# A change to a kernel

A Trainium2 kernel in raw Bass. Each change is traced through the code before it is run; then its result is given, and at the end why.

## The inputs

From the reference program:

~~~python
D_MODEL = 1024
BATCH = 1
SEQ = 256
DEPTH = 2
DEC_BATCH = 1
DEC_SEQ = 64
PAST_LEN = 128
CHUNK = 64
PLE_DIM = 256
D_FF = 2816
EPS = 1e-6
GLA_HEADS = 4
GLA_DK = D_MODEL // 2 // GLA_HEADS
GLA_DV = D_MODEL // GLA_HEADS
GLA_RANK = 16
GLA_TAU = 16.0
SWA_HEADS = 16
SWA_KV_HEADS = 4
SWA_GROUP = SWA_HEADS // SWA_KV_HEADS
SWA_HD = D_MODEL // SWA_HEADS
WINDOW = 128
WIN_CHUNKS = WINDOW // CHUNK
SPLITS = (D_MODEL, D_MODEL,
          GLA_HEADS * GLA_DK, GLA_HEADS * GLA_DK, GLA_HEADS * GLA_DV, GLA_HEADS * GLA_DV, GLA_RANK,
          SWA_HEADS * SWA_HD, SWA_KV_HEADS * SWA_HD, SWA_KV_HEADS * SWA_HD)
D_IN = sum(SPLITS)
kernel_name = 'hybrid_gla_swa_sink_macaron_stream_step'
_drawn_inputs = setup_inputs
def setup_inputs(seed: int = 0) -> dict:
    key = jax.random.key(seed)
    ks = jax.random.split(key, 32)
    nrm = jax.random.normal
    D = D_MODEL
    win = min(WINDOW, PAST_LEN)
    def gain(k, width):
        return 1.0 + 0.02 * nrm(k, (DEPTH, width), jnp.float32)
    return {
        'x_prompt': nrm(ks[0], (BATCH, SEQ, D), jnp.float32),
        'x_sample': nrm(ks[1], (DEC_BATCH, DEC_SEQ, D), jnp.float32),
        'p_prompt': nrm(ks[2], (DEPTH, BATCH, SEQ, PLE_DIM), jnp.float32),
        'p_sample': nrm(ks[3], (DEPTH, DEC_BATCH, DEC_SEQ, PLE_DIM), jnp.float32),
        'cache_swa_k': nrm(ks[4], (DEPTH, DEC_BATCH, win, SWA_KV_HEADS, SWA_HD), jnp.float32),
        'cache_swa_v': nrm(ks[5], (DEPTH, DEC_BATCH, win, SWA_KV_HEADS, SWA_HD), jnp.float32),
        'state_gla': 0.5 * nrm(ks[6], (DEPTH, DEC_BATCH, GLA_HEADS, GLA_DK, GLA_DV), jnp.float32),
        'g_ffn1': gain(ks[7], D),
        'w_ffn1_up': nrm(ks[8], (DEPTH, D, 2 * D_FF), jnp.float32) * D ** -0.5,
        'w_ffn1_down': nrm(ks[9], (DEPTH, D_FF, D), jnp.float32) * D_FF ** -0.5,
        'g_mix': gain(ks[10], D),
        'w_in': nrm(ks[11], (DEPTH, D, D_IN), jnp.float32) * D ** -0.5,
        'w_gla_a2': nrm(ks[12], (DEPTH, GLA_RANK, GLA_HEADS * GLA_DK), jnp.float32) * GLA_RANK ** -0.5,
        'b_gla_a': 0.01 * nrm(ks[13], (DEPTH, GLA_HEADS * GLA_DK), jnp.float32),
        'g_gla': gain(ks[14], GLA_HEADS * GLA_DV),
        'swa_sinks': 0.5 * nrm(ks[15], (DEPTH, SWA_HEADS), jnp.float32),
        'w_out': nrm(ks[16], (DEPTH, D, D), jnp.float32) * D ** -0.5,
        'g_ffn2': gain(ks[17], D),
        'w_ffn2_up': nrm(ks[18], (DEPTH, D, 2 * D_FF), jnp.float32) * D ** -0.5,
        'w_ffn2_down': nrm(ks[19], (DEPTH, D_FF, D), jnp.float32) * D_FF ** -0.5,
        'g_ple': gain(ks[20], D),
        'w_ple_gate': nrm(ks[21], (DEPTH, D, D), jnp.float32) * D ** -0.5,
        'w_ple': nrm(ks[22], (DEPTH, PLE_DIM, D), jnp.float32) * PLE_DIM ** -0.5,
        'g_final': 1.0 + 0.02 * nrm(ks[23], (D,), jnp.float32),
    }
def setup_inputs(seed=0):
    import zlib
    import numpy as np
    out = dict(_drawn_inputs(seed))
    spreads = {}
    factors = {'g_ffn1': 4.087,
     'b_gla_a': 8.0,
     'g_gla': 29.828,
     'swa_sinks': 64.0,
     'g_ffn2': 5.87,
     'g_ple': 64.0,
     'g_final': 8.417}
    for name, (base, spread) in spreads.items():
        noise = np.random.default_rng([zlib.crc32(name.encode()), seed]).standard_normal(out[name].shape)
        drawn = base * np.exp(spread * noise) if base else spread * noise
        out[name] = __import__('jax').numpy.asarray(drawn.astype(out[name].dtype))
    for name, factor in factors.items():
        out[name] = (out[name] * factor).astype(out[name].dtype)
    return out
~~~

## The kernel

This version passes the check below. Parts that the changes do not touch are left out, as marked.

~~~python
from contextlib import ExitStack
import concourse.bass as bass
from concourse import mybir
P = 128
D = 1024
DEPTH = 2
DFF = 2816
T_PROMPT, T_SAMPLE = 256, 64
T = T_PROMPT + T_SAMPLE
KD_ = D // P
FF = DFF // P
COLS = 256
EPS = 1e-6
HEADS, DK, DV, RANK, TAU = 4, 128, 256, 16, 16.0
KVH, HD, CACHE = 4, 64, 128
PLE = 256
C_GA, C_GB, C_QA, C_KA, C_VA, C_RA, C_LR, C_QB, C_KB, C_VB = (
    0, 1024, 2048, 2560, 3072, 4096, 5120, 5136, 6160, 6416)
MIX = ([("rank", C_LR)] + [("ka", C_KA + COLS * i) for i in range(2)] + [("qa", C_QA + COLS * i) for i in range(2)]
       + [("va", C_VA + COLS * i) for i in range(4)] + [("kb", C_KB), ("vb", C_VB)]
       + [("qb", C_QB + COLS * i) for i in range(4)] + [("ga", C_GA + COLS * i) for i in range(4)]
       + [("ra", C_RA + COLS * i) for i in range(4)] + [("gb", C_GB + COLS * i) for i in range(4)])
KIND = [k for k, _ in MIX]
FIRST = {k: KIND.index(k) for k in set(KIND)}
PAIRS = FF // 2
PARTS = [(0, 6), (6, 6), (12, 5), (17, 5)]
U1 = 0
D1 = U1 + 2 * PAIRS
W_MIX = D1 + 4 * len(PARTS)
W_OUT = W_MIX + len(MIX)
U2 = W_OUT + 4
D2 = U2 + 2 * PAIRS
W_PLE = D2 + 4 * len(PARTS)
W_PG = W_PLE + 1
UNITS = W_PG + 4
RAW_SLOTS, SPLIT_SLOTS = 4, 2
assert UNITS % RAW_SLOTS == 0 and UNITS % SPLIT_SLOTS == 0
def kept_by(w):
    return sum(k not in ("rank", "kb", "ra") for k in KIND[:w + 1])
HALVES = [64, 32, 16, 8, 4, 2, 1]
N_CONSTS = 8 + 3 + 2 * (2 * len(HALVES) - 1)
G_FFN1, G_MIX, G_FFN2, G_PLE, G_GLA, B_DECAY, VECS = 0, 8, 16, 24, 32, 40, 44
class Event:
    def __init__(self, sem, per_layer, start=0):
        self.sem, self.per_layer, self.start = sem, per_layer, start
    def __call__(self, layer, n):
        return self.sem, layer * self.per_layer + (n + self.start)
def trunk_kernel(nc, xT, peT, kcT, vc, s0, vecs, g_final, sinks,
# ... lines 49 to 51 left out
    ALU, ACT, AX = mybir.AluOpType, mybir.ActivationFunctionType, mybir.AxisListType
# ... lines 53 to 61 left out
    with ctx:
        def sb(name, shape, dt=fp32):
            return ctx.enter_context(nc.sbuf_tensor(name, shape, dt))
# ... lines 65 to 69 left out
        u_lo = sb("u_lo", [P, KD_ * T + 64], f32r)
        sq_acc = sb("sq_acc", [P, 2, T])
        sq = sb("sq", [P, 2, T])
        root = sb("root", [P, T])
        scale = sb("scale", [P, T])
        wide = sb("wide", [P, 2, T])
        ones = sb("ones", [P, P])
        ident = sb("ident", [P, P])
# ... lines 78 to 81 left out
        gfin = sb("gfin", [P, KD_])
        nsink = sb("nsink", [P, DEPTH * 16])
        eps = sb("eps", [P, 1])
        row_max = sb("row_max_t", [P, 2, 3])
        shift = sb("shift_t", [P, 2, 3])
        sink_d = sb("sink_d", [P, 2, 3])
        sums = sb("sums_t", [P, 2, 3])
        den = sb("den_t", [P, 2, 3])
        last_decay = sb("last_decay", [P, HEADS, 2])
        with ExitStack() as ffn:
            def fb(name, shape, dt=fp32):
                return ffn.enter_context(nc.sbuf_tensor(name, shape, dt))
            h_hi = fb("h_hi", [P, FF, T], f32r)
            h_lo = fb("h_lo", [P, FF, T], f32r)
            gate = fb("gate", [P, 2, T])
            h_wide = fb("h_wide", [P, 2, T])
            pe_raw = fb("pe_raw", [P, 2, T])
            pe_hi = fb("pe_hi", [P, 2, T], f32r)
            pe_lo = fb("pe_lo", [P, 2, T], f32r)
            ple = fb("ple", [P, KD_, T])
        mix = ExitStack()
        with mix:
            def mb(name, shape, dt=fp32):
                return mix.enter_context(nc.sbuf_tensor(name, shape, dt))
            qk = mb("qk", [P, 2 * HEADS * T + 64])
            bo = mb("bo", [P, KD_ * T])
            span = mb("span", [P, HEADS * T])
            wk = mb("wk", [P, HEADS * T + 64 + 3 * 512])
            vg = mb("vg", [P, 3 * HEADS * DV])
            s_prompt = mb("s_prompt", [P, HEADS, DV])
            s_sample = mb("s_sample", [P, HEADS, DV])
            qs = mb("qs", [P, KD_, T])
            kd = mb("kd", [P, KVH, T + CACHE])
            vs = mb("vs", [P, 3, KVH * HD])
            vs_shift = mb("vs_shift", [P, 2, KVH * HD])
            vcache = mb("vcache", [P, KVH * HD])
        q_gla = qk[:, 0:HEADS * T].rearrange("p (h t) -> p h t", h=HEADS)
        k_gla = qk[:, HEADS * T:2 * HEADS * T].rearrange("p (h t) -> p h t", h=HEADS)
        k_flat = qk[:, HEADS * T:2 * HEADS * T + 64]
        gate_a = qk[:, 0:KD_ * T].rearrange("p (c t) -> p c t", c=KD_)
        cum = bo[:, 0:HEADS * T].rearrange("p (h t) -> p h t", h=HEADS)
        o_gla = bo[:, :].rearrange("p (c t) -> p c t", c=KD_)
        span_h = span[:, :].rearrange("p (h t) -> p h t", h=HEADS)
        pair_flat = wk[:, 0:HEADS * T + 64]
        pair = wk[:, 0:HEADS * T].rearrange("p (h t) -> p h t", h=HEADS)
        k_rows = wk[:, HEADS * T + 64:].rearrange("p (t c) -> p t c", t=3)
        rank = wk[0:RANK, HEADS * T + 64:HEADS * T + 64 + T]
        wa2 = wk[0:RANK, HEADS * T + 64 + T:HEADS * T + 64 + T + HEADS * DK]
        probs = wk[:, 0:1024].rearrange("p (e c) -> p e c", e=2)
        probs_t = wk[:, 1024:2048].rearrange("p (e c) -> p e c", e=2)
        v_gla = vg[:, :].rearrange("p (t c) -> p t c", t=3)
        gate_b = vg[:, 0:KD_ * T].rearrange("p (c t) -> p c t", c=KD_)
        sets = [ctx.enter_context(nc.psum_tensor(f"set{i}", [P, 2, 512], fp32)) for i in range(2)]
        aux = ctx.enter_context(nc.psum_tensor("aux", [P, 4, 512], fp32))
        def ev(name, per_layer, start=0):
            return Event(ctx.enter_context(nc.semaphore(name)), per_layer, start)
        raw_loaded = [ev(f"raw_loaded{i}", 16 * UNITS // RAW_SLOTS) for i in range(RAW_SLOTS)]
        high_done = ev("high_done", UNITS)
        split_done = ev("split_done", UNITS, RAW_SLOTS)
        products_done = ev("products_done", UNITS, SPLIT_SLOTS)
        x_ready = ev("x_ready", 16, 2)
        sq_ready = ev("sq_ready", 16, 4)
        acc_ready = ev("acc_ready", 8, 2)
        norm_sum = ev("norm_sum", 4)
        norm_root = ev("norm_root", 4)
        norm_scale = ev("norm_scale", 4)
        u_wide = ev("u_wide", 40)
        u_high = ev("u_high", 40)
        u_ready = ev("u_ready", 40)
        silu_done = ev("silu_done", 2 * PAIRS)
        h_full = ev("h_full", 2 * PAIRS)
        h_high = ev("h_high", 2 * PAIRS)
        h_ready = ev("h_ready", 2 * PAIRS)
        pe_loaded = ev("pe_loaded", 16)
        pe_high = ev("pe_high", 1)
        pe_ready = ev("pe_ready", 1)
        ple_done = ev("ple_done", 3)
        ple_kept = ev("ple_kept", 4)
        pg_gate = ev("pg_gate", 4)
        pg_prod = ev("pg_prod", 4)
        mix_loaded = ev("mix_loaded", 16 * 5)
        stored = ev("stored", 16 * 8)
        mix_kept = ev("mix_kept", kept_by(len(MIX) - 1))
        kb_kept = ev("kb_kept", 4)
        ra_read = ev("ra_read", 4)
        ra_gate = ev("ra_gate", 4)
        ra_tanh = ev("ra_tanh", 4)
        oa_gated = ev("oa_gated", 4)
        ob_gated = ev("ob_gated", 4)
        rank_kept = ev("rank_kept", 1)
        pads_cleared = ev("pads_cleared", 2)
        v_half = ev("v_half", 5)
        logits = ev("logits", 1)
        logit_full = ev("logit_full", HEADS)
        logit_floor = ev("logit_floor", 1)
        logit_abs = ev("logit_abs", 1)
        logit_exp = ev("logit_exp", 1)
        logit_log = ev("logit_log", 1)
        cum_done = ev("cum_done", 3 * HEADS)
        diag_done = ev("diag_done", 1)
        diag_kept = ev("diag_kept", 1)
        span_done = ev("span_done", 2 * len(HALVES))
        span_exp = ev("span_exp", len(HALVES))
        pair_done = ev("pair_done", 2 * len(HALVES))
        level_done = ev("level_done", len(HALVES))
        level_kept = ev("level_kept", 2 * len(HALVES))
        carry_exp = ev("carry_exp", 1)
        q_carried = ev("q_carried", 1)
        key_span = ev("key_span", 2)
        key_exp = ev("key_exp", 1)
        k_carried = ev("k_carried", 1)
        last_exp = ev("last_exp", 1)
        keys_turned = ev("keys_turned", 1)
        keys_kept = ev("keys_kept", 1)
        keys_tail = ev("keys_tail", 1)
        state_sum = ev("state_sum", 3)
        state_first = ev("state_first", 1)
        state_new = ev("state_new", 2 * HEADS)
        gla_out = ev("gla_out", 2)
        gla_kept = ev("gla_kept", 2)
        gla_sq = ev("gla_sq", 2)
        gla_sum = ev("gla_sum", 2)
        gla_root = ev("gla_root", 2)
        gla_scale = ev("gla_scale", 2)
        gla_norm = ev("gla_norm", 8)
        v_shifted = ev("v_shifted", 3)
        p_zeroed = ev("p_zeroed", 1)
        scores_done = ev("scores_done", 8)
        max_done = ev("max_done", 32)
        shift_done = ev("shift_done", 8)
        sink_diff = ev("sink_diff", 8)
        probs_done = ev("probs_done", 64)
        sink_exp = ev("sink_exp", 8)
        den_done = ev("den_done", 8)
        recip_done = ev("recip_done", 8)
        scaled = ev("scaled", 24)
        turned = ev("turned", 8)
        turned_kept = ev("turned_kept", 16)
        turned_odd = ev("turned_odd", 16)
        heads_out = ev("heads_out", 8)
        heads_kept = ev("heads_kept", 8)
        consts = ev("consts", 0)
        loaded = ev("loaded", 0)
# ... lines 225 to 232 left out
        def _(sp):
            def load(layer, v, src, n_k, cols, extra=0, ahead=None):
                slot = v % RAW_SLOTS
                sp.wait_ge(*split_done(layer, v + extra - (RAW_SLOTS - 1)))
                if ahead is not None:
                    ahead(layer)
                dst = raw[slot][:, 0:n_k * cols].rearrange("p (k c) -> p k c", k=n_k)
                sp.dma_start(dst, src).then_inc(raw_loaded[slot].sem, 16)
            def load_up(layer, first, w):
                with sp.Fori(0, PAIRS // 2) as i:
                    for j in range(4):
                        c0 = DFF * (j % 2) + COLS * (j // 2)
                        load(layer, first + j, w[layer, :, :, bass.ds(i * (2 * COLS) + c0, COLS)], KD_, COLS, i * 4)
                for j in range(2):
                    c0 = DFF * j + COLS * (PAIRS - 1)
                    load(layer, first + 2 * (PAIRS - 1) + j, w[layer, :, :, c0:c0 + COLS], KD_, COLS)
            def load_down(layer, first, w):
                with sp.Fori(0, 4) as g:
                    for j, (k0, n) in enumerate(PARTS):
                        load(layer, first + j, w[layer, :, k0:k0 + n, bass.ds(g * COLS, COLS)], n, COLS, g * 4)
            def copy(dst, src, event, *waits):
                for wait in waits:
                    sp.wait_ge(*wait)
                sp.dma_start(dst, src).then_inc(event.sem, 16)
            def store_keys(layer):
                copy(pk[layer], kd[0:HD, :, T_PROMPT - P:T_PROMPT], stored, kb_kept(layer, 4), mix_loaded(layer, 80))
                copy(sk[layer, :, :, 0:CACHE - T_SAMPLE], kd[0:HD, :, T + T_SAMPLE:], stored)
                copy(sk[layer, :, :, CACHE - T_SAMPLE:], kd[0:HD, :, T_PROMPT:T], stored)
# ... lines 261 to 300 left out
            def const(ins):
                count[0] += 1
                ins.then_inc(consts.sem, 1)
            def after_const():
                pool.wait_ge(consts.sem, count[0])
# ... lines 306 to 335 left out
        def _(act):
            def high(layer, v, size=2048, extra=0):
                act.wait_ge(*raw_loaded[v % RAW_SLOTS](layer, 16 * (v // RAW_SLOTS + 1) + extra * 4))
                act.wait_ge(*products_done(layer, v + extra - (SPLIT_SLOTS - 1)))
                act.activation(w_hi[v % SPLIT_SLOTS][:, 0:size], raw[v % RAW_SLOTS][:, 0:size], ACT.Copy).then_inc(high_done.sem, 1)
            def square(layer, n, g):
                act.wait_ge(*x_ready(layer, 4 * (n - 1) + g + 1))
                if g == 0:
                    act.wait_ge(*norm_sum(layer, n))
                elif g >= 2:
                    act.wait_ge(*acc_ready(layer, 2 * (n - 1) + g - 1))
                dst = sq_acc if g == 0 else sq
                act.activation(dst[:, :, :], x[:, 2 * g:2 * g + 2, :], ACT.Square).then_inc(sq_ready.sem, 1)
            def norm(layer, n):
                act.wait_ge(*norm_sum(layer, n + 1))
                act.activation(root[:, :], aux[:, 0, 0:T], ACT.Sqrt, scale=1.0 / D, bias=eps[:, 0:1]).then_inc(norm_root.sem, 1)
                u0 = 8 * (n if n < 2 else n + 1)
                for c in range(KD_):
                    act.wait_ge(*u_wide(layer, u0 + c + 1))
                    act.activation(u_hi[:, c * T:(c + 1) * T], wide[:, c % 2, :], ACT.Copy).then_inc(u_high.sem, 1)
            def silu(layer, n, k=0):
                act.wait_ge(*h_full(layer, n))
                act.activation(gate[:, :, :], sets[k][:, :, 0:T], ACT.Silu).then_inc(silu_done.sem, 1)
            def hidden_high(layer, n, pair_index):
                act.wait_ge(*h_full(layer, n + 1))
                act.activation(h_hi[:, bass.ds(pair_index * 2, 2), :], h_wide[:, :, :], ACT.Copy).then_inc(h_high.sem, 1)
            def ffn(layer, first, f):
                high(layer, first + 1)
                with act.Fori(0, (PAIRS - 1) // 2) as i:
                    for j in range(2):
                        v = first + 2 * (j + 1)
                        high(layer, v, extra=i * 4)
                        silu(layer, f * PAIRS + i * 2 + j)
                        high(layer, v + 1, extra=i * 4)
                        hidden_high(layer, f * PAIRS + i * 2 + j, i * 2 + j)
                down = first + 2 * PAIRS
                sizes = [n * COLS for _, n in PARTS]
                high(layer, down, sizes[0])
                silu(layer, f * PAIRS + PAIRS - 1)
                high(layer, down + 1, sizes[1])
                hidden_high(layer, f * PAIRS + PAIRS - 1, PAIRS - 1)
                high(layer, down + 2, sizes[2])
                high(layer, down + 3, sizes[3])
# ... lines 379 to 385 left out
            def keep(layer, w):
# ... lines 387 to 396 left out
                elif kind == "qa":
                    act.activation(q_gla[:, 2 * i:2 * i + 2, :], src[:, :, 0:T], ACT.Copy, scale=DK ** -0.5).then_inc(mix_kept.sem, 1)
                elif kind in ("va", "vb"):
                    dst = v_gla[:, :, i * COLS:(i + 1) * COLS] if kind == "va" else vs[:, :, :]
                    act.activation(dst[:, 0:2, :], src[:, 0, :].rearrange("p (t c) -> p t c", t=2), ACT.Copy).then_inc(v_half.sem, 1)
                    act.activation(dst[:, 2, :], src[:, 1, 0:COLS], ACT.Copy).then_inc(mix_kept.sem, 1)
                elif kind == "qb":
                    act.activation(qs[:, 2 * i:2 * i + 2, :], src[:, :, 0:T], ACT.Copy).then_inc(mix_kept.sem, 1)
                elif kind == "ga":
                    if i == 0:
                        act.wait_ge(*k_carried(layer, 1))
                    act.activation(gate_a[:, 2 * i:2 * i + 2, :], src[:, :, 0:T], ACT.Tanh, scale=0.5).then_inc(mix_kept.sem, 1)
                elif kind == "ra":
                    if i > 0:
                        act.wait_ge(*ra_gate(layer, i))
                    act.activation(sq[:, :, :], src[:, :, 0:T], ACT.Tanh, scale=0.5).then_inc(ra_tanh.sem, 1)
                elif kind == "gb":
                    if i == 0:
                        act.wait_ge(*state_sum(layer, 3))
                    act.activation(gate_b[:, 2 * i:2 * i + 2, :], src[:, :, 0:T], ACT.Tanh, scale=0.5).then_inc(mix_kept.sem, 1)
            def level_exp(layer, i):
                act.wait_ge(*span_done(layer, 2 * i + 2))
                n = T_PROMPT if HALVES[i] == 64 else T
                act.activation(span_h[:, :, 0:n], span_h[:, :, 0:n], ACT.Exp, scale=1.0 / TAU).then_inc(span_exp.sem, 1)
            def attend(layer, w):
                if w == 2:
                    act.wait_ge(*logit_full(layer, HEADS))
                    act.activation(pair[:, :, :], span_h[:, :, :], ACT.Abs).then_inc(logit_abs.sem, 1)
                    act.wait_ge(*logit_abs(layer, 1))
                    act.activation(pair[:, :, :], pair[:, :, :], ACT.Exp, scale=-1.0).then_inc(logit_exp.sem, 1)
                    act.wait_ge(*logit_exp(layer, 1))
                    act.activation(pair[:, :, :], pair[:, :, :], ACT.Ln, bias=1.0).then_inc(logit_log.sem, 1)
                if w == 4:
                    level_exp(layer, 0)
                if w == 5:
                    level_exp(layer, 1)
                if 7 <= w < 7 + len(HALVES) - 2:
                    level_exp(layer, w - 5)
                if w == 12:
                    act.wait_ge(*pair_done(layer, 2 * len(HALVES)))
                    act.activation(span_h[:, :, P:T], cum[:, :, P:T], ACT.Exp, scale=1.0 / TAU).then_inc(carry_exp.sem, 1)
                if w == 13:
                    act.wait_ge(*key_span(layer, 2))
                    act.activation(span[:, :], span[:, :], ACT.Exp, scale=1.0 / TAU).then_inc(key_exp.sem, 1)
                    act.activation(last_decay[:, :, :], cum[:, :, 255:T:64], ACT.Exp, scale=1.0 / TAU).then_inc(last_exp.sem, 1)
                if w == 14:
                    act.wait_ge(*keys_turned(layer, 1))
                    act.activation(k_rows[:, 0:2, :], aux[:, 0:2, :], ACT.Copy).then_inc(keys_kept.sem, 1)
                    act.wait_ge(*state_sum(layer, 1))
                    act.activation(s_prompt[:, :, :], aux[:, 0:2, :].rearrange("p b (h v) -> p (b h) v", h=2), ACT.Copy).then_inc(state_first.sem, 1)
                if w in (15, 16):
                    r = w - 15
                    act.wait_ge(*gla_kept(layer, r + 1))
                    act.activation(span_h[:, :, :], o_gla[:, 4 * r:4 * r + 4, :], ACT.Square).then_inc(gla_sq.sem, 1)
                    act.wait_ge(*gla_sum(layer, r + 1))
                    if r == 1:
                        act.wait_ge(*gla_norm(layer, 4))
                    act.activation(wide[:, :, :], aux[:, 2 * r:2 * r + 2, 0:T], ACT.Sqrt, scale=1.0 / DV, bias=eps[:, 0:1]).then_inc(gla_root.sem, 1)
                if 19 <= w <= 26:
                    c = w - 19
                    act.wait_ge(*turned(layer, c + 1))
                    if c > 0:
                        act.wait_ge(*heads_out(layer, c))
                    act.activation(probs_t[:, 0, 0:320], aux[:, 2, 0:320], ACT.Copy).then_inc(turned_kept.sem, 1)
                    act.activation(probs_t[0:64, 0, 320:512], aux[0:64, 2, 320:512], ACT.Copy).then_inc(turned_kept.sem, 1)
                if 18 <= w <= 25:
                    c = w - 18
                    act.wait_ge(*shift_done(layer, c + 1))
                    if c == 0:
                        act.wait_ge(*p_zeroed(layer, 1))
                    act.wait_ge(*recip_done(layer, c))
                    for e in range(2):
                        for lo, hi, c0, c1, col in ((0, 64, 0, 64, 0), (64, P, 0, P, 0), (0, P, 128, 320, 1), (0, 64, 320, 512, 2)):
                            act.activation(probs[lo:hi, e, c0:c1], aux[lo:hi, e, c0:c1], ACT.Exp, scale=HD ** -0.5,
                                           bias=shift[lo:hi, e, col:col + 1], accum_out=sums[lo:hi, e, col:col + 1]).then_inc(probs_done.sem, 1)
                    act.wait_ge(*sink_diff(layer, c + 1))
                    act.activation(sink_d[:, :, :], sink_d[:, :, :], ACT.Exp).then_inc(sink_exp.sem, 1)
            act.wait_ge(loaded.sem, 64)
            act.activation(sq_acc[:, :, :], x[:, 0:2, :], ACT.Square).then_inc(sq_ready.sem, 1)
            for g in range(1, 4):
                if g > 1:
                    act.wait_ge(acc_ready.sem, g - 1)
                act.activation(sq[:, :, :], x[:, 2 * g:2 * g + 2, :], ACT.Square).then_inc(sq_ready.sem, 1)
            act.wait_ge(consts.sem, N_CONSTS)
            with act.Fori(0, DEPTH) as layer:
                high(layer, U1)
                norm(layer, 0)
                ffn(layer, U1, 0)
                high(layer, W_MIX, KD_ * P)
                square(layer, 1, 3)
                norm(layer, 1)
                for w in range(len(MIX)):
                    if w >= 1:
                        keep(layer, w - 1)
                    high(layer, W_MIX + w + 1)
                    attend(layer, w)
                keep(layer, len(MIX) - 1)
                for c in range(KD_):
                    act.wait_ge(*u_wide(layer, 16 + c + 1))
                    act.activation(u_hi[:, c * T:(c + 1) * T], wide[:, c % 2, :], ACT.Copy).then_inc(u_high.sem, 1)
                for j in range(4):
                    high(layer, W_OUT + j + 1)
                    square(layer, 2, j)
                norm(layer, 2)
                act.wait_ge(*stored(layer, 128))
                ffn(layer, U2, 1)
                act.wait_ge(*pe_loaded(layer, 16))
                act.activation(pe_hi[:, :, :], pe_raw[:, :, :], ACT.Copy).then_inc(pe_high.sem, 1)
                high(layer, W_PLE)
                square(layer, 3, 3)
                high(layer, W_PG)
                for c in range(4):
                    if c < 3:
                        act.wait_ge(*ple_done(layer, c + 1))
                    else:
                        act.wait_ge(*products_done(layer, W_PLE + 1))
                    act.activation(ple[:, 2 * c:2 * c + 2, :], sets[c % 2][:, :, 0:T], ACT.Copy).then_inc(ple_kept.sem, 1)
                    if c == 1:
                        norm(layer, 3)
                for j in range(4):
                    if j < 3:
                        high(layer, W_PG + j + 1)
                    act.wait_ge(*products_done(layer, W_PG + j + 1))
                    if j > 0:
                        act.wait_ge(*x_ready(layer, 12 + j))
                    act.activation(gate[:, :, :], sets[j % 2][:, :, 0:T], ACT.Sigmoid).then_inc(pg_gate.sem, 1)
                    square(layer, 4, j)
            act.wait_ge(final_sum.sem, 1)
            act.activation(root[:, :], aux[:, 0, 0:T], ACT.Sqrt, scale=1.0 / D, bias=eps[:, 0:1]).then_inc(final_root.sem, 1)
        @block.vector
        def _(dve):
            def low(layer, v, size=2048, extra=0):
                dve.wait_ge(*high_done(layer, v + extra + 1))
                s = v % SPLIT_SLOTS
                dve.tensor_tensor(w_lo[s][:, 0:size], raw[v % RAW_SLOTS][:, 0:size],
                                  w_hi[s][:, 0:size].bitcast(fp32), ALU.subtract).then_inc(split_done.sem, 1)
            def residual(layer, n, g, last_unit, factor):
                dve.wait_ge(*products_done(layer, last_unit + 1))
                xs = x[:, 2 * g:2 * g + 2, :]
                dve.scalar_tensor_tensor(out=xs, in0=sets[g % 2][:, :, 0:T], scalar=factor, in1=xs,
                                         op0=ALU.mult, op1=ALU.add).then_inc(x_ready.sem, 1)
            def add_squares(layer, n, g):
                dve.wait_ge(*sq_ready(layer, 4 * (n - 1) + g + 1))
                if g == 2:
                    dve.wait_ge(*acc_ready(layer, 2 * (n - 1) + 1))
                dve.tensor_tensor(sq_acc[:, :, :], sq_acc[:, :, :], sq[:, :, :], ALU.add).then_inc(acc_ready.sem, 1)
            def norm(layer, n):
                gain = [G_FFN1, G_MIX, G_FFN2, G_PLE][n]
# ... lines 545 to 548 left out
                def widen(c):
                    if c >= 2:
                        dve.wait_ge(*u_ready(layer, u0 + c - 1))
                    dve.scalar_tensor_tensor(out=wide[:, c % 2, :], in0=x[:, c, :],
                                             scalar=vec[:, bass.ds(layer * VECS + gain + c, 1)], in1=scale[:, :],
                                             op0=ALU.mult, op1=ALU.mult).then_inc(u_wide.sem, 1)
                widen(0)
                for c in range(KD_):
# ... lines 557 to 559 left out
                    cols = slice(c * T, (c + 1) * T)
                    dve.tensor_tensor(u_lo[:, cols], wide[:, c % 2, :], u_hi[:, cols].bitcast(fp32), ALU.subtract).then_inc(u_ready.sem, 1)
            def hidden(layer, n, up_unit, extra=0):
                dve.wait_ge(*silu_done(layer, n + 1))
                dve.wait_ge(*products_done(layer, up_unit + extra + 1))
                dve.wait_ge(*h_ready(layer, n))
                dve.tensor_tensor(h_wide[:, :, :], gate[:, :, :], sets[1][:, :, 0:T], ALU.mult).then_inc(h_full.sem, 1)
            def hidden_low(layer, n, pair_index):
                dve.wait_ge(*h_high(layer, n + 1))
                dst = bass.ds(pair_index * 2, 2)
                dve.tensor_tensor(h_lo[:, dst, :], h_wide[:, :, :], h_hi[:, dst, :].bitcast(fp32), ALU.subtract).then_inc(h_ready.sem, 1)
            def ffn(layer, first, f):
                low(layer, first + 1)
                with dve.Fori(0, (PAIRS - 1) // 2) as i:
                    for j in range(2):
                        v = first + 2 * (j + 1)
                        low(layer, v, extra=i * 4)
                        hidden(layer, f * PAIRS + i * 2 + j, v - 1, i * 4)
                        low(layer, v + 1, extra=i * 4)
                        hidden_low(layer, f * PAIRS + i * 2 + j, i * 2 + j)
                down = first + 2 * PAIRS
                sizes = [n * COLS for _, n in PARTS]
                low(layer, down, sizes[0])
                hidden(layer, f * PAIRS + PAIRS - 1, down - 1)
                low(layer, down + 1, sizes[1])
                hidden_low(layer, f * PAIRS + PAIRS - 1, PAIRS - 1)
                low(layer, down + 2, sizes[2])
                low(layer, down + 3, sizes[3])
# ... lines 588 to 596 left out
            def level_span(layer, i):
                half = HALVES[i]
                n = T_PROMPT if half == 64 else T
                if i > 0:
                    dve.wait_ge(*pair_done(layer, 2 * i))
                b = cum[:, :, 0:n].rearrange("p h (b w r) -> p h b w r", w=2, r=half)
                s = span_h[:, :, 0:n].rearrange("p h (b w r) -> p h b w r", w=2, r=half)
                ref = b[:, :, :, 0, half - 1:half].broadcast_to([P, HEADS, n // (2 * half), half])
                dve.tensor_tensor(s[:, :, :, 1, :], b[:, :, :, 1, :], ref, ALU.subtract).then_inc(span_done.sem, 1)
                dve.tensor_tensor(s[:, :, :, 0, :], ref, b[:, :, :, 0, :], ALU.subtract).then_inc(span_done.sem, 1)
            def level_pair(layer, i):
                half = HALVES[i]
                n = T_PROMPT if half == 64 else T
                dve.wait_ge(*span_exp(layer, i + 1))
                if i > 0:
                    dve.wait_ge(*level_done(layer, i))
                if i > 1:
                    dve.wait_ge(*level_kept(layer, 2 * i - 2))
                for side, src in ((1, q_gla), (0, k_gla)):
                    def halves(t):
                        return t[:, :, 0:n].rearrange("p h (b w r) -> p h b w r", w=2, r=half)[:, :, :, side, :]
                    dve.tensor_tensor(halves(pair), halves(src), halves(span_h), ALU.mult).then_inc(pair_done.sem, 1)
            def level_keep(layer, i):
                half = HALVES[i]
                n = T_PROMPT if half == 64 else T
                for j in range(2):
                    out = sT[:, 2 * j:2 * j + 2, 0:n].rearrange("p h (b w r) -> p h b w r", w=2, r=half)[:, :, :, 1, :]
                    src = aux[:, 2 * (i % 2) + j, 0:n].rearrange("p (h b r) -> p h b r", h=2, r=half)
                    m = masks[:, i, 0:n // 2].bitcast(u16).rearrange("p (o b r) -> p o b r", o=1, r=half)
                    dve.copy_predicated(out, m.broadcast_to([P, 2, n // (2 * half), half]), src).then_inc(level_kept.sem, 1)
            def attend(layer, w):
# ... lines 628 to 677 left out
                if w in (15, 16):
# ... lines 679 to 684 left out
                    dve.wait_ge(*gla_root(layer, r + 1))
                    dve.reciprocal(wide[:, :, :], wide[:, :, :]).then_inc(gla_scale.sem, 1)
                    dve.wait_ge(*gla_scale(layer, r + 1))
                    for c in range(4):
                        o = o_gla[:, 4 * r + c, :]
                        dve.scalar_tensor_tensor(out=o, in0=o, scalar=vec[:, bass.ds(layer * VECS + G_GLA + 4 * r + c, 1)],
                                                 in1=wide[:, c // 2, :], op0=ALU.mult, op1=ALU.mult).then_inc(gla_norm.sem, 1)
                if w == 17:
                    for t, s in ((0, s_prompt), (1, s_sample)):
# ... lines 694 to 698 left out
                    dve.tensor_copy(vs_shift[0:64, 0, :], vs[64:P, 0, :]).then_inc(v_shifted.sem, 1)
                    dve.tensor_copy(vs_shift[64:P, 0, :], vs[0:64, 1, :]).then_inc(v_shifted.sem, 1)
                    dve.tensor_copy(vs_shift[0:64, 1, :], vs[64:P, 1, :]).then_inc(v_shifted.sem, 1)
                    dve.memset(probs[0:64, :, 64:P], 0.0).then_inc(p_zeroed.sem, 1)
                if 19 <= w <= 26:
                    c = w - 19
                    dve.wait_ge(*turned(layer, c + 1))
                    if c > 0:
                        dve.wait_ge(*heads_out(layer, c))
                    dve.tensor_copy(probs_t[:, 1, 0:320], aux[:, 3, 0:320]).then_inc(turned_odd.sem, 1)
                    dve.tensor_copy(probs_t[0:64, 1, 320:512], aux[0:64, 3, 320:512]).then_inc(turned_odd.sem, 1)
                if 18 <= w <= 25:
                    c = w - 18
                    dve.wait_ge(*scores_done(layer, c + 1))
                    for lo, hi, c0, c1, col in ((0, 64, 0, 64, 0), (64, P, 0, P, 0), (0, P, 128, 320, 1), (0, 64, 320, 512, 2)):
                        dve.tensor_reduce(row_max[lo:hi, :, col:col + 1], aux[lo:hi, 0:2, c0:c1], AX.X, ALU.max).then_inc(max_done.sem, 1)
                    dve.wait_ge(*max_done(layer, 4 * c + 4))
                    if c > 0:
                        dve.wait_ge(*probs_done(layer, 8 * c))
                    minus_sink = nsink[:, bass.ds(layer * 16 + 2 * c, 2)].rearrange("p (e o) -> p e o", o=1).broadcast_to([P, 2, 3])
                    dve.scalar_tensor_tensor(out=shift[:, :, :], in0=row_max[:, :, :], scalar=-HD ** -0.5, in1=minus_sink,
                                             op0=ALU.mult, op1=ALU.min).then_inc(shift_done.sem, 1)
                    dve.wait_ge(*shift_done(layer, c + 1))
                    dve.tensor_tensor(sink_d[:, :, :], shift[:, :, :], minus_sink, ALU.subtract).then_inc(sink_diff.sem, 1)
                    dve.wait_ge(*probs_done(layer, 8 * c + 8))
                    dve.wait_ge(*sink_exp(layer, c + 1))
                    dve.tensor_tensor(den[:, :, :], sums[:, :, :], sink_d[:, :, :], ALU.add).then_inc(den_done.sem, 1)
                    dve.wait_ge(*den_done(layer, c + 1))
                    dve.reciprocal(den[:, :, :], den[:, :, :]).then_inc(recip_done.sem, 1)
                    dve.wait_ge(*recip_done(layer, c + 1))
                    for lo, hi, c0, c1, col in ((0, P, 0, P, 0), (0, P, 128, 320, 1), (0, 64, 320, 512, 2)):
                        pr = probs[lo:hi, :, c0:c1]
                        dve.tensor_tensor(pr, pr, den[lo:hi, :, col:col + 1].broadcast_to([hi - lo, 2, c1 - c0]), ALU.mult).then_inc(scaled.sem, 1)
                if 19 <= w <= 26:
                    c = w - 19
                    dve.wait_ge(*heads_out(layer, c + 1))
                    dve.tensor_copy(qs[:, c, :], aux[:, 2, 0:T]).then_inc(heads_kept.sem, 1)
            def keep(layer, w):
                kind = KIND[w]
                i = w - FIRST[kind]
                src = sets[(w - 1) % 2]
                if kind == "kb":
                    dve.wait_ge(*products_done(layer, W_MIX + w + 1))
                    for odd in range(2):
                        for dst in range(2):
                            dve.tensor_copy(kd[64 * dst:64 * dst + 64, odd:KVH:2, 0:T],
                                            src[64 * odd:64 * odd + 64, :, 0:T]).then_inc(kb_kept.sem, 1)
                elif kind == "ra":
                    dve.wait_ge(*ra_tanh(layer, i + 1))
                    dve.scalar_tensor_tensor(out=sq[:, :, :], in0=sq[:, :, :], scalar=1.0, in1=src[:, :, 0:T],
                                             op0=ALU.add, op1=ALU.mult).then_inc(ra_read.sem, 1)
                    dve.wait_ge(*ra_read(layer, i + 1))
                    g = gate_a[:, 2 * i:2 * i + 2, :]
                    dve.scalar_tensor_tensor(out=g, in0=g, scalar=1.0, in1=sq[:, :, :], op0=ALU.add, op1=ALU.mult).then_inc(ra_gate.sem, 1)
                    dve.wait_ge(*ra_gate(layer, i + 1))
                    dve.wait_ge(*gla_norm(layer, 8))
                    o = o_gla[:, 2 * i:2 * i + 2, :]
                    dve.scalar_tensor_tensor(out=o, in0=o, scalar=0.25, in1=g, op0=ALU.mult, op1=ALU.mult).then_inc(oa_gated.sem, 1)
                elif kind == "gb":
                    dve.wait_ge(*mix_kept(layer, kept_by(w)))
                    dve.wait_ge(*heads_kept(layer, 2 * i + 2))
                    g = gate_b[:, 2 * i:2 * i + 2, :]
                    dve.scalar_tensor_tensor(out=g, in0=g, scalar=1.0, in1=qs[:, 2 * i:2 * i + 2, :],
                                             op0=ALU.add, op1=ALU.mult).then_inc(ob_gated.sem, 1)
            dve.wait_ge(loaded.sem, 64)
            dve.memset(u_hi[:, KD_ * T:].bitcast(fp32), 0.0).then_inc(vec_init.sem, 1)
            dve.memset(u_lo[:, KD_ * T:].bitcast(fp32), 0.0).then_inc(vec_init.sem, 1)
            dve.memset(scale[:, 0:1], 0.0).then_inc(split_done.sem, RAW_SLOTS)
            dve.memset(root[:, 0:1], 0.0).then_inc(products_done.sem, SPLIT_SLOTS)
            dve.memset(wide[:, 0, 0:1], 0.0).then_inc(x_ready.sem, 2)
            dve.tensor_scalar(nsink[:, :], nsink[:, :], -1.0, None, ALU.mult).then_inc(vec_init.sem, 1)
            dve.wait_ge(vec_init.sem, 3)
            for g in (1, 2):
                dve.wait_ge(sq_ready.sem, g + 1)
                if g == 2:
                    dve.wait_ge(acc_ready.sem, 1)
                dve.tensor_tensor(sq_acc[:, :, :], sq_acc[:, :, :], sq[:, :, :], ALU.add).then_inc(acc_ready.sem, 1)
            dve.wait_ge(consts.sem, N_CONSTS)
            with dve.Fori(0, DEPTH) as layer:
                low(layer, U1)
                norm(layer, 0)
                ffn(layer, U1, 0)
                low(layer, W_MIX, KD_ * P)
                residual(layer, 1, 3, W_MIX - 1, 0.5)
                norm(layer, 1)
                for w in range(len(MIX)):
                    if w >= 1:
                        keep(layer, w - 1)
                    if w == 6:
                        dve.wait_ge(*diag_done(layer, 1))
                    low(layer, W_MIX + w + 1)
                    attend(layer, w)
                keep(layer, len(MIX) - 1)
                dve.wait_ge(*oa_gated(layer, 4))
                dve.wait_ge(*ob_gated(layer, 4))
                dve.wait_ge(*products_done(layer, W_OUT))
                def merge(c):
                    if c >= 2:
                        dve.wait_ge(*u_ready(layer, 16 + c - 1))
                    dve.scalar_tensor_tensor(out=wide[:, c % 2, :], in0=gate_b[:, c, :], scalar=0.5, in1=o_gla[:, c, :],
                                             op0=ALU.mult, op1=ALU.add).then_inc(u_wide.sem, 1)
                merge(0)
                for c in range(KD_):
                    if c + 1 < KD_:
                        merge(c + 1)
                    dve.wait_ge(*u_high(layer, 16 + c + 1))
                    cols = slice(c * T, (c + 1) * T)
                    dve.tensor_tensor(u_lo[:, cols], wide[:, c % 2, :], u_hi[:, cols].bitcast(fp32), ALU.subtract).then_inc(u_ready.sem, 1)
                for j in range(4):
                    low(layer, W_OUT + j + 1)
                    residual(layer, 2, j, W_OUT + j, 1.0)
                    if j in (2, 3):
                        add_squares(layer, 2, j - 1)
                norm(layer, 2)
                dve.wait_ge(*stored(layer, 128))
                ffn(layer, U2, 1)
                dve.wait_ge(*pe_high(layer, 1))
                dve.tensor_tensor(pe_lo[:, :, :], pe_raw[:, :, :], pe_hi[:, :, :].bitcast(fp32), ALU.subtract).then_inc(pe_ready.sem, 1)
                low(layer, W_PLE)
                residual(layer, 3, 3, W_PLE - 1, 0.5)
                low(layer, W_PG)
                norm(layer, 3)
                for j in range(4):
                    if j < 3:
                        low(layer, W_PG + j + 1)
                    dve.wait_ge(*pg_gate(layer, j + 1))
                    dve.wait_ge(*ple_kept(layer, j + 1))
                    e = ple[:, 2 * j:2 * j + 2, :]
                    dve.tensor_tensor(e, e, gate[:, :, :], ALU.mult).then_inc(pg_prod.sem, 1)
                    dve.wait_ge(*pg_prod(layer, j + 1))
                    xs = x[:, 2 * j:2 * j + 2, :]
                    dve.tensor_tensor(xs, xs, e, ALU.add).then_inc(x_ready.sem, 1)
                    if j in (2, 3):
                        add_squares(layer, 4, j - 1)
            dve.wait_ge(final_root.sem, 1)
            dve.reciprocal(scale[:, :], root[:, :]).then_inc(final_scale.sem, 1)
            dve.wait_ge(final_scale.sem, 1)
            for c in range(KD_):
                dve.scalar_tensor_tensor(out=x[:, c, :], in0=x[:, c, :], scalar=gfin[:, c:c + 1], in1=scale[:, :],
                                         op0=ALU.mult, op1=ALU.mult).then_inc(y_done.sem, 1)
        @block.tensor
        def _(pe):
            def product(out, lhs_hi, lhs_lo, rhs_hi, rhs_lo, start, stop, weights_move=False):
                pe.matmul(out, lhs_hi, rhs_hi, start=start, stop=False)
                pe.matmul(out, lhs_hi, rhs_lo, start=False, stop=False)
                return pe.matmul(out, lhs_lo, rhs_hi, start=False, stop=stop)
# ... lines 845 to 857 left out
            def unit_by_token(layer, v, dst, middle=None):
                pe.wait_ge(*split_done(layer, v + 1))
                s = v % SPLIT_SLOTS
                for t in range(3):
                    if middle is not None and t == 1:
                        middle()
                    out = dst[:, 0, t * COLS:(t + 1) * COLS] if t < 2 else dst[:, 1, 0:COLS]
                    for k in range(KD_):
                        tok = slice(k * T + t * P, k * T + (t + 1) * P)
                        w = slice(k * COLS, (k + 1) * COLS)
                        mm = product(out, u_hi[:, tok], u_lo[:, tok], w_hi[s][:, w], w_lo[s][:, w], k == 0, k == KD_ - 1)
                mm.then_inc(products_done.sem, 1)
            def u_of(t):
                return lambda k: t[:, k * T:(k + 1) * T]
            def into(n):
                return lambda m: sets[n][:, m, 0:T]
            def sum_squares(sem_wait_acc, sem_wait_sq, done):
                pe.wait_ge(*sem_wait_acc)
                for m in range(2):
                    pe.matmul(aux[:, 0, 0:T], ones[:, :], sq_acc[:, m, :], start=m == 0, stop=False)
                pe.wait_ge(*sem_wait_sq)
                for m in range(2):
                    mm = pe.matmul(aux[:, 0, 0:T], ones[:, :], sq[:, m, :], start=False, stop=m == 1)
                mm.then_inc(done.sem, 1)
            def norm(layer, n):
                sum_squares(acc_ready(layer, 2 * n), sq_ready(layer, 4 * n), norm_sum)
            def fresh_u(layer, n):
                return lambda k: pe.wait_ge(*u_ready(layer, 8 * n + k + 1))
            def ffn(layer, first, f, n_u):
                for j in range(2):
                    unit(layer, first + j, into(j), u_of(u_hi), u_of(u_lo), before=fresh_u(layer, n_u) if j == 0 else None)
                with pe.Fori(1, PAIRS) as p:
                    pe.wait_ge(*silu_done(layer, f * PAIRS + p))
                    unit(layer, first, into(0), u_of(u_hi), u_of(u_lo), extra=p * 2)
                    pe.wait_ge(*h_full(layer, f * PAIRS + p))
                    unit(layer, first + 1, into(1), u_of(u_hi), u_of(u_lo), extra=p * 2)
                down = first + 2 * PAIRS
                n = 1 if f == 0 else 3
                with pe.Fori(0, 2) as i:
                    for b in range(2):
                        pe.wait_ge(*h_ready(layer, f * PAIRS + PAIRS - 1))
                        pe.wait_ge(*(silu_done if b == 0 else h_full)(layer, (f + 1) * PAIRS))
                        pe.wait_ge(*x_ready(layer, 4 * (n - 1) + i * 2 + b - 1))
                        for q, (k0, cnt) in enumerate(PARTS):
                            if q == 3:
                                pe.wait_ge(*h_ready(layer, (f + 1) * PAIRS))
                            unit(layer, down + 4 * b + q, into(b), lambda k: h_hi[:, k0 + k, :], lambda k: h_lo[:, k0 + k, :],
                                 n_k=cnt, first=q == 0, last=q == 3, extra=i * 8)
            def wait_kept(layer, w):
                kind = KIND[w]
                if kind == "kb":
                    pe.wait_ge(*kb_kept(layer, 4))
                elif kind == "ra":
                    pe.wait_ge(*ra_read(layer, w - FIRST["ra"] + 1))
                else:
                    pe.wait_ge(*mix_kept(layer, kept_by(w)))
# ... lines 914 to 959 left out
            def state_products(layer, t, bank):
                rows = T_SAMPLE if t == 2 else P
                for h in range(HEADS):
                    mm = pe.matmul(aux[:, bank + h // 2, (h % 2) * DV:(h % 2 + 1) * DV], k_rows[0:rows, t, h * DK:(h + 1) * DK],
                                   v_gla[0:rows, t, h * DV:(h + 1) * DV], start=True, stop=True)
                mm.then_inc(state_sum.sem, 1)
            def gla_products(layer, r):
                for n in range(4):
                    h, c0 = 2 * r + n // 2, (n % 2) * P
                    v = h * DV + c0
                    out = aux[:, n, :]
                    pe.matmul(out[:, 0:P], v_gla[:, 0, v:v + P], sT[:, h, 0:P], start=True, stop=True)
                    pe.matmul(out[:, P:2 * P], v_gla[:, 1, v:v + P], sT[:, h, P:2 * P], start=True, stop=False)
                    pe.matmul(out[:, P:2 * P], s_prompt[:, h, c0:c0 + P], pair[:, h, P:2 * P], start=False, stop=True)
                    pe.matmul(out[:, 2 * P:T], v_gla[0:64, 2, v:v + P], sT[0:64, h, 2 * P:T], start=True, stop=False)
                    mm = pe.matmul(out[:, 2 * P:T], s_sample[:, h, c0:c0 + P], pair[:, h, 2 * P:T], start=False, stop=True)
                mm.then_inc(gla_out.sem, 1)
            def gla_sums(layer, r):
                pe.wait_ge(*gla_kept(layer, r + 1))
                pe.wait_ge(*gla_sq(layer, r + 1))
                for n in range(2):
                    for c in range(2):
                        mm = pe.matmul(aux[:, 2 * r + n, 0:T], ones[:, :], span_h[:, 2 * n + c, :], start=c == 0, stop=c == 1)
                mm.then_inc(gla_sum.sem, 1)
            def within(layer, w):
                if w == 14:
                    pe.wait_ge(*keys_kept(layer, 1))
                    state_products(layer, 0, 0)
                if w in (15, 16):
                    gla_sums(layer, w - 15)
                if w == 17:
                    pe.wait_ge(*gla_root(layer, 2))
                    state_products(layer, 2, 2)
                if 19 <= w <= 26:
                    heads(layer, w - 19)
# ... lines 995 to 1095 left out
def kernel(**inputs):
# ... lines 1097 to 1100 left out
    def chunks(v):
        return np.moveaxis(v.reshape(*v.shape[:-1], -1, P), -1, -2)
    def columns(prompt, sample):
        both = np.concatenate([prompt, sample], axis=-2)
        return np.moveaxis(chunks(both), -3, -1)
# ... lines 1106 to 1123 left out
    for name, v in ins.items():
        v = np.ascontiguousarray(v)
        arrays[name] = v
        aps.append(nc.dram_tensor(name, v.shape, mybir.dt.from_np(v.dtype), kind="ExternalInput").ap())
    for name, shape in outs.items():
        aps.append(nc.dram_tensor(name, shape, mybir.dt.float32, kind="ExternalOutput").ap())
# ... lines 1130 to 1139 left out
~~~

## The check

Each version is built for the chip and then run in the instruction-level simulator with its race detector on. The run must end, and the outputs must be finite and agree with the reference within bounds. A version can fail by a data race, a semaphore race, a deadlock, NaN or inf, wrong values, a read of memory that it has not written, or a refusal by the build. The simulator fills memory that was never written with NaN and refuses most reads of bytes that still belong to an earlier tile.

## Change 1, to the kernel above

~~~diff
--- before.py
+++ after.py
@@ -149,9 +149,9 @@
         u_high = ev("u_high", 40)
         u_ready = ev("u_ready", 40)
         silu_done = ev("silu_done", 2 * PAIRS)
-        h_full = ev("h_full", 2 * PAIRS)
+        h_full = ev("h_full", 2 * PAIRS, 1)
         h_high = ev("h_high", 2 * PAIRS)
-        h_ready = ev("h_ready", 2 * PAIRS)
+        h_ready = ev("h_ready", 2 * PAIRS, 1)
         pe_loaded = ev("pe_loaded", 16)
         pe_high = ev("pe_high", 1)
         pe_ready = ev("pe_ready", 1)
@@ -464,7 +464,8 @@
                     act.wait_ge(*shift_done(layer, c + 1))
                     if c == 0:
                         act.wait_ge(*p_zeroed(layer, 1))
-                    act.wait_ge(*recip_done(layer, c))
+                    if c > 0:
+                        act.wait_ge(*recip_done(layer, c))
                     for e in range(2):
                         for lo, hi, c0, c1, col in ((0, 64, 0, 64, 0), (64, P, 0, P, 0), (0, P, 128, 320, 1), (0, 64, 320, 512, 2)):
                             act.activation(probs[lo:hi, e, c0:c1], aux[lo:hi, e, c0:c1], ACT.Exp, scale=HD ** -0.5,
@@ -766,6 +767,8 @@
             dve.memset(scale[:, 0:1], 0.0).then_inc(split_done.sem, RAW_SLOTS)
             dve.memset(root[:, 0:1], 0.0).then_inc(products_done.sem, SPLIT_SLOTS)
             dve.memset(wide[:, 0, 0:1], 0.0).then_inc(x_ready.sem, 2)
+            dve.memset(wide[:, 0, 1:2], 0.0).then_inc(h_full.sem, 1)
+            dve.memset(wide[:, 0, 2:3], 0.0).then_inc(h_ready.sem, 1)
             dve.tensor_scalar(nsink[:, :], nsink[:, :], -1.0, None, ALU.mult).then_inc(vec_init.sem, 1)
             dve.wait_ge(vec_init.sem, 3)
             for g in (1, 2):
~~~

### Trace

1. The diff, hunk by hunk.
 - `h_full` and `h_ready` gain `start=1`, so each wait target rises by one.
 - ACT's `recip_done(layer, c)` wait in `attend` is now issued only for c > 0. It stood before the writes of `probs`, `sums` and `sink_d`.
 - DVE gains two one-column memsets, `wide[:, 0, 1:2]` (increments `h_full` by 1) and `wide[:, 0, 2:3]` (increments `h_ready` by 1).

2. Arithmetic of `h_full`. `Event.__call__` returns `layer * per_layer + (n + start)`, now 22·layer + n + 1. The printed increments are the new memset and `hidden`, which runs once per pair. PAIRS = 11 and there are two FFNs, so each layer adds 22. After hidden number n of layer L the value is 1 + 22L + n + 1, and the target `h_full(L, n + 1)` is the same number. Layer 0, n=0: `silu` waits for 1, met by the memset; `hidden_high` waits for 2, met by the first `hidden`. Middle, n=10: `silu` waits for 11, which is the memset plus ten hiddens. Second FFN of layer 0, n=11: target 12, after eleven hiddens. Layer 1, n=0: target 23 = 1 + 22. Last, `h_full(1, 22)` = 45, the final value.

3. Does any wait bypass the shift? PE uses `h_full(layer, f * PAIRS + p)` in its loop and `(silu_done if b == 0 else h_full)(layer, (f + 1) * PAIRS)` in the down product. Both go through `Event`. For p=1 the target is 2, meaning hidden 0 has read `sets[1]` before `unit(layer, first + 1, into(1), ...)` overwrites it. The protection has the strength it had before. `silu_done` has no new start and no new increment, so the selected event stays consistent.

4. `h_ready`. `hidden_low` increments it 22 times per layer. DVE's `dve.wait_ge(*h_ready(layer, n))` at layer 0, n=0 has target 1, supplied by a memset earlier in its own stream. At n=1 it is 2, after the first `hidden_low`, which is issued earlier than hidden 1. PE's `h_ready(layer, 10)` asks for 11 and `h_ready(layer, 11)` asks for 12, reached after the eleventh `hidden_low`. For f=1 in layer 1 the last target is 45, equal to 1 + 44. No target exceeds the supply.

5. Could the start increments make a cycle? DVE issues them after `dve.wait_ge(loaded.sem, 64)` alone. ACT also waits for `loaded` 64 at its head, and its first `h_full` wait comes much later, in `ffn`. No new increment depends on ACT or PE.

6. Could different increments meet one wait? All printed increments of each semaphore are on DVE. The Trainium skill's PSUM page describes the Vector queue as strict FIFO. Hidden 0 additionally waits for `silu_done(0, 1)`, which ACT raises only after its own target-1 wait. For `h_ready`, `hidden_low` waits for `h_high`, which follows `h_full` 2, itself behind DVE's `h_ready` 1 wait. Thus the first wait is ordered before the second increment in both cases.

7. Do the memsets collide with users of `wide`? Columns 1 and 2 are distinct from column 0 of the old memset, and none of the three overlap. The operands are fp32 SBUF writes on VectorE, which are legal. The next writer is `widen(0)`, also DVE. Between them stand `dve.wait_ge(vec_init.sem, 3)`, whose third increment is on `tensor_scalar` queued after both memsets, and `consts`. ACT reads `wide` only after `u_wide`, raised by the full-width `widen`. Zeros in columns 1 and 2 are overwritten before any reader.

8. What did the removed wait order? For layer 0, c=0 its target was 0, so nothing. For layer 1, c=0 it was 8: all layer 0 reciprocals. The concern is ACT overwriting `sums` while DVE still reads the layer 0, c=7 values. ACT still waits for `shift_done(1, 1)` = 9. DVE raises that in layer 1, after it waited in layer 0 for `den_done(0, 8)` and `recip_done(0, 8)`. The read of `sums` and `sink_d` is therefore complete by an observed semaphore.

9. `probs` at layer 1, c=0: ACT also waits for `p_zeroed(1, 1)` = 2, raised by DVE in layer 1 long after the layer 0 `scaled` writes. PE's reads of layer 0 `probs` were followed by `turned(0, 8)`, which ACT itself waited for at w=26. For c=1..7 the wait is unchanged: targets 1..7 in layer 0 and 9..15 in layer 1.

10. Parts of `ffn`, `attend`, `norm` and `unit` are left out, so an unseen raw use of `.sem` cannot be excluded; every printed wait on the shifted events uses the call form.

11. Weighing: targets and supplies rise together, the start values come unconditionally, and the dropped wait is implied by `shift_done`. The riskiest new access is ACT's first write of `sums` and `probs` in layer 1, closed by `act.wait_ge(*shift_done(layer, c + 1))` behind DVE's own `recip_done` wait. The version is forecast to pass.

Verdict before the run: it passes the check (chance of passing: 96 in 100).

### Result

The version passed the check.

## Why change 1 passed

A near version failed with a data race:

~~~text
RaceCondition: Single-core race (core 0)
WRITE(sq_acc) without proper synchronization with prior op WRITE(sq_acc) which is DVE instruction #6, but this WRITE is only synchronized with DVE instructions through #0.
Prior Instruction I-1912 : DVE Memset out=[dt.float32@sq_acc_set:[[640, 128], [1, 1]]] mode=Const constant=0  update:S[h_full]++1
Current Instruction I-723 : ACT Activation wait:S[loaded]>=64 out=[dt.float32@sq_acc_set:[[640, 128], [1, 640]]] in=[dt.float32@x_set:[[2560, 128], [1, 640]], 0, 1, 0] func=ActivationFunctionType.Square  update:S[sq_ready]++1
~~~

From that version to this one:

~~~diff
--- before.py
+++ after.py
@@ -768,6 +768,6 @@
             dve.memset(root[:, 0:1], 0.0).then_inc(products_done.sem, SPLIT_SLOTS)
             dve.memset(wide[:, 0, 0:1], 0.0).then_inc(x_ready.sem, 2)
-            dve.memset(sq_acc[:, 0, 0:1], 0.0).then_inc(h_full.sem, 1)
-            dve.memset(sq[:, 0, 0:1], 0.0).then_inc(h_ready.sem, 1)
+            dve.memset(wide[:, 0, 1:2], 0.0).then_inc(h_full.sem, 1)
+            dve.memset(wide[:, 0, 2:3], 0.0).then_inc(h_ready.sem, 1)
             dve.tensor_scalar(nsink[:, :], nsink[:, :], -1.0, None, ALU.mult).then_inc(vec_init.sem, 1)
             dve.wait_ge(vec_init.sem, 3)
~~~

The change could most easily have broken at the memory chosen for the two start memsets. ACT begins with `act.wait_ge(loaded.sem, 64)` and then writes `sq_acc`, so nothing orders it behind DVE's opening memsets. In the near version, `dve.memset(sq_acc[:, 0, 0:1], 0.0)` carried the `h_full` increment. The message pairs that memset, I-1912, with ACT's Square, I-723, which waits only for `loaded`. The neighbouring `sq` memset likely had the same exposure, but the message does not name it.

Here both memsets write `wide`, in columns 1 and 2. In the printed lines the next write of `wide` comes from DVE's own `widen(0)`, behind `dve.wait_ge(vec_init.sem, 3)`. ACT first reads `wide` after `act.wait_ge(*u_wide(layer, u0 + c + 1))`. That wait keeps ACT behind the memsets.

The counts hold because `start` and supply both rise by one: the last targets are 22 + 22 + 1 = 45, and the supply is 1 + 44. Dropping the c = 0 `recip_done` wait is safe because `shift_done(1, 1)` comes after DVE's layer 0 `recip_done` wait.

The rule, from the message and the code: a dummy write that carries a start increment needs bytes whose first user on another engine is ordered behind it, for example by a wait for its own increment or for that of a later compute instruction of the same engine.

On a chip. No chip run of this version is shown, and a pass in the simulator leaves that open.

The trace in hindsight. The forecast was right. Step 7 decided it: it followed columns 1 and 2 of `wide` to `widen` and to ACT's `u_wide` wait. Steps 2 to 4 recount correctly, with 45 as the last value of each shifted event, and steps 8 and 9 correctly replace the dropped wait by `shift_done` 9 and `p_zeroed` 2. Step 11 ranks ACT's layer 1 writes as riskiest, while the near run shows the home of the memsets was at least as delicate. Steps 7 and 9 lean partly on left-out lines, of `norm` and of the PE code behind `turned`; step 10 states that limit in general. The pass settles, for the simulator, the doubt about an unseen raw use of the two events.

To carry over. When a start value is supplied by a dummy write, check both that target and supply rise together and that the first access to those bytes by another engine is ordered behind the write, for example by a wait for its own increment or for that of a later compute instruction of the same engine. A wait on `loaded` alone does not order ACT behind DVE's opening memsets.
